# Early fetch and split of the weights at the boundary between the two layers, with the last modulation block moved into the layer-1 norm

A Trainium2 kernel in Tile, reviewed for correctness before it was run.

## The reference

~~~python
import jax, jax.numpy as jnp
from jax import lax
import numpy as np
D_MODEL = 1024
BATCH = 1
SEQ = 512
DEPTH = 2
CTX_LEN = 256
GRID_W = 64
EXPAND = 2
D_INNER = EXPAND * D_MODEL
HG_KEY_DIM = 128
HG_HEADS = D_INNER // HG_KEY_DIM
HG_VAL_DIM = D_INNER // HG_HEADS
HG_CHUNK = 64
RG_BLOCK = 256
RG_HEADS = D_INNER // RG_BLOCK
RG_CONV_W = 4
RG_C = 8.0
N_HG = (DEPTH + 1) // 2
N_RG = DEPTH // 2
EPS = 1e-6
kernel_name = 'hybrid_hgrn2_rglru_prefix_dit'
F32 = jnp.float32
def _rms(x, g):
    xf = x.astype(F32)
    return xf * lax.rsqrt(jnp.mean(xf * xf, axis=-1, keepdims=True) + EPS) * g.astype(F32)
def _heads(a):
    B, T, _ = a.shape
    return a.reshape(B, T, HG_HEADS, -1).transpose(0, 2, 1, 3)
def _hgrn2_chunk_scan(q, k, logf, v, s0):
    B, H, T, K = q.shape
    V = v.shape[-1]
    n = T // HG_CHUNK
    def chunks(a):
        return a.reshape(B, H, n, HG_CHUNK, a.shape[-1]).transpose(2, 0, 1, 3, 4)
    lower_tri = jnp.tril(jnp.ones((HG_CHUNK, HG_CHUNK), dtype=bool))[:, :, None]
    def step(S, inp):
        qc, kc, gc, vc = inp
        b = jnp.cumsum(gc, axis=2)
        diff = b[:, :, :, None, :] - b[:, :, None, :, :]
        decay = jnp.exp(jnp.where(lower_tri, diff, -jnp.inf))
        scores = jnp.einsum('bhtk,bhsk,bhtsk->bhts', qc, kc, decay)
        o = (jnp.einsum('bhts,bhsv->bhtv', scores, vc)
             + jnp.einsum('bhtk,bhkv->bhtv', qc * jnp.exp(b), S))
        b_last = b[:, :, -1:, :]
        S = (jnp.exp(b_last[:, :, 0, :])[..., None] * S
             + jnp.einsum('bhsk,bhsv->bhkv', kc * jnp.exp(b_last - b), vc))
        return S, o
    S, o = lax.scan(step, s0, (chunks(q), chunks(k), chunks(logf), chunks(v)))
    o = o.transpose(1, 2, 0, 3, 4).reshape(B, H, T, V)
    return o, S
def hgrn2_mixer(h_ctx, h_lat, w_in, lb, norm_g, w_out, need_ctx):
    def prep(hh):
        q, v, zf, zb, g = jnp.split(hh @ w_in, 5, axis=-1)
        q = jax.nn.silu(q.astype(F32))
        def forget(z):
            f = lb + (1.0 - lb) * jax.nn.sigmoid(z.astype(F32))
            return _heads(jnp.log(f)), _heads(1.0 - f)
        return _heads(q), _heads(v.astype(F32)), forget(zf), forget(zb), g
    def run(q, k, logf, v, s0, reverse):
        if reverse:
            q, k, logf, v = (jnp.flip(a, axis=2) for a in (q, k, logf, v))
        o, s = _hgrn2_chunk_scan(q, k, logf, v, s0)
        if reverse:
            o = jnp.flip(o, axis=2)
        return o, s
    def readout(o, g):
        B, H, T, V = o.shape
        o = _rms(o.transpose(0, 2, 1, 3), norm_g.reshape(H, V)).reshape(B, T, H * V)
        o = o * jax.nn.silu(g.astype(F32))
        return o.astype(w_out.dtype) @ w_out
    B = h_lat.shape[0]
    s0 = jnp.zeros((B, HG_HEADS, HG_KEY_DIM, HG_VAL_DIM), F32)
    qc, vc, (gcf, kcf), (gcb, kcb), g_c = prep(h_ctx)
    ocf, sf = run(qc, kcf, gcf, vc, s0, False)
    ocb, sb = run(qc, kcb, gcb, vc, s0, True)
    ql, vl, (glf, klf), (glb, klb), g_l = prep(h_lat)
    olf, _ = run(ql, klf, glf, vl, sf, False)
    olb, _ = run(ql, klb, glb, vl, sb, True)
    y = readout(olf + olb, g_l)
    yc = readout(ocf + ocb, g_c) if need_ctx else None
    return yc, y
def _conv_centred(xb, conv_w, conv_b):
    E = xb.shape[-1]
    y = lax.conv_general_dilated(xb, conv_w[:, None, :].astype(xb.dtype), window_strides=(1,),
                                 padding=[(2, 1)], dimension_numbers=('NWC', 'WIO', 'NWC'),
                                 feature_group_count=E)
    return y + conv_b
def _linear_scan(a, u, h0):
    def combine(l, r):
        return (l[0] * r[0], r[0] * l[1] + r[1])
    A, Bv = lax.associative_scan(combine, (a, u), axis=1)
    return A * h0[:, None, :] + Bv
def rglru_mixer(h_ctx, h_lat, w_in, conv_w, conv_b, w_a, b_a, w_x, b_x, lam, w_out, need_ctx):
    B, T, _ = h_lat.shape
    rows = T // GRID_W
    h_lat = h_lat.reshape(B, rows, GRID_W, -1).transpose(0, 2, 1, 3).reshape(B, T, -1)
    def prep(hh):
        xb, g = jnp.split(hh @ w_in, 2, axis=-1)
        return _conv_centred(xb, conv_w, conv_b).astype(F32), g
    def coeffs(xb, d):
        Bq, Tq, _ = xb.shape
        xh = xb.reshape(Bq, Tq, RG_HEADS, RG_BLOCK)
        r = jax.nn.sigmoid(jnp.einsum('bthi,hij->bthj', xh, w_a[d].astype(F32)).reshape(Bq, Tq, D_INNER)
                           + b_a[d].astype(F32))
        ig = jax.nn.sigmoid(jnp.einsum('bthi,hij->bthj', xh, w_x[d].astype(F32)).reshape(Bq, Tq, D_INNER)
                            + b_x[d].astype(F32))
        log_a = -RG_C * r * jax.nn.softplus(-lam[d].astype(F32))
        a = jnp.exp(log_a)
        u = jnp.sqrt(-jnp.expm1(2.0 * log_a)) * (ig * xb)
        return a, u
    def run(a, u, h0, reverse):
        if reverse:
            a, u = jnp.flip(a, axis=1), jnp.flip(u, axis=1)
        h = _linear_scan(a, u, h0)
        last = h[:, -1]
        if reverse:
            h = jnp.flip(h, axis=1)
        return h, last
    def readout(hsum, g):
        return (hsum * jax.nn.silu(g.astype(F32))).astype(w_out.dtype) @ w_out
    h0 = jnp.zeros((B, D_INNER), F32)
    xc, g_c = prep(h_ctx)
    ycf, hf = run(*coeffs(xc, 0), h0, False)
    ycb, hb = run(*coeffs(xc, 1), h0, True)
    xl, g_l = prep(h_lat)
    ylf, _ = run(*coeffs(xl, 0), hf, False)
    ylb, _ = run(*coeffs(xl, 1), hb, True)
    y = readout(ylf + ylb, g_l)
    y = y.reshape(B, GRID_W, rows, -1).transpose(0, 2, 1, 3).reshape(B, T, -1)
    yc = readout(ycf + ycb, g_c) if need_ctx else None
    return yc, y
def setup_inputs(seed: int = 0) -> dict:
    key = jax.random.key(seed)
    ks = jax.random.split(key, 24)
    n = jax.random.normal
    D, E = D_MODEL, D_INNER
    u = jax.random.uniform(ks[21], (N_RG, 2, E), minval=0.9, maxval=0.999)
    s = u ** (1.0 / RG_C)
    return {
        'x': n(ks[0], (BATCH, SEQ, D), F32),
        'c': n(ks[1], (BATCH, D), F32),
        'ctx': n(ks[2], (BATCH, CTX_LEN, D), F32),
        'c_ctx': n(ks[3], (D,), F32),
        'ada_w': n(ks[4], (DEPTH, D, 3 * D), F32) * (0.5 * D ** -0.5),
        'ada_b': n(ks[5], (DEPTH, 3 * D), F32) * 0.02,
        'norm_g': 1.0 + 0.02 * n(ks[6], (DEPTH, D), F32),
        'final_norm_g': 1.0 + 0.02 * n(ks[7], (D,), F32),
        'hg_w_in': n(ks[8], (N_HG, D, 5 * E), F32) * D ** -0.5,
        'hg_lower_bounds': n(ks[9], (DEPTH + 1, E), F32) * 0.5,
        'hg_norm_g': 1.0 + 0.02 * n(ks[10], (N_HG, E), F32),
        'hg_w_out': n(ks[11], (N_HG, E, D), F32) * E ** -0.5,
        'rg_w_in': n(ks[12], (N_RG, D, 2 * E), F32) * D ** -0.5,
        'rg_conv_w': n(ks[13], (N_RG, RG_CONV_W, E), F32) * RG_CONV_W ** -0.5,
        'rg_conv_b': n(ks[14], (N_RG, E), F32) * 0.02,
        'rg_w_a': n(ks[15], (N_RG, 2, RG_HEADS, RG_BLOCK, RG_BLOCK), F32) * RG_BLOCK ** -0.5,
        'rg_b_a': n(ks[16], (N_RG, 2, E), F32) * 0.02,
        'rg_w_x': n(ks[17], (N_RG, 2, RG_HEADS, RG_BLOCK, RG_BLOCK), F32) * RG_BLOCK ** -0.5,
        'rg_b_x': n(ks[18], (N_RG, 2, E), F32) * 0.02,
        'rg_lambda': jnp.log(s) - jnp.log1p(-s),
        'rg_w_out': n(ks[19], (N_RG, E, D), F32) * E ** -0.5,
    }
def reference(x, c, ctx, c_ctx, ada_w, ada_b, norm_g, final_norm_g, hg_w_in, hg_lower_bounds,
              hg_norm_g, hg_w_out, rg_w_in, rg_conv_w, rg_conv_b, rg_w_a, rg_b_a, rg_w_x, rg_b_x,
              rg_lambda, rg_w_out):
    sc = jax.nn.silu(c)
    scc = jax.nn.silu(c_ctx)
    lb_all = jnp.cumsum(jax.nn.softmax(hg_lower_bounds.astype(F32), axis=0), axis=0)
    for i in range(DEPTH):
        shift, scale, gate = jnp.split(sc @ ada_w[i] + ada_b[i], 3, axis=-1)
        shift_c, scale_c, gate_c = jnp.split(scc @ ada_w[i] + ada_b[i], 3, axis=-1)
        h = (_rms(x, norm_g[i]) * (1.0 + scale[:, None]) + shift[:, None]).astype(x.dtype)
        hc = (_rms(ctx, norm_g[i]) * (1.0 + scale_c) + shift_c).astype(ctx.dtype)
        need_ctx = i < DEPTH - 1
        j = i // 2
        if i % 2 == 0:
            yc, y = hgrn2_mixer(hc, h, hg_w_in[j], lb_all[i], hg_norm_g[j], hg_w_out[j], need_ctx)
        else:
            yc, y = rglru_mixer(hc, h, rg_w_in[j], rg_conv_w[j], rg_conv_b[j], rg_w_a[j], rg_b_a[j],
                                rg_w_x[j], rg_b_x[j], rg_lambda[j], rg_w_out[j], need_ctx)
        x = (x + gate[:, None] * y).astype(x.dtype)
        if need_ctx:
            ctx = (ctx + gate_c * yc).astype(ctx.dtype)
    return _rms(x, final_norm_g).astype(x.dtype)
_drawn_inputs = setup_inputs
def setup_inputs(seed=0):
    import zlib
    import numpy as np
    out = dict(_drawn_inputs(seed))
    spreads = {}
    factors = {'norm_g': 4.749,
     'final_norm_g': 8.62,
     'hg_lower_bounds': 8.0,
     'hg_norm_g': 8.0,
     'rg_b_a': 41.837,
     'rg_b_x': 30.854,
     'rg_conv_b': 3.24}
    for name, (base, spread) in spreads.items():
        noise = np.random.default_rng([zlib.crc32(name.encode()), seed]).standard_normal(out[name].shape)
        drawn = base * np.exp(spread * noise) if base else spread * noise
        out[name] = __import__('jax').numpy.asarray(drawn.astype(out[name].dtype))
    for name, factor in factors.items():
        out[name] = (out[name] * factor).astype(out[name].dtype)
    return out
~~~

## The kernel before

This version passed the check below.

Parts that the change does not touch are left out, as marked.

~~~python
from contextlib import ExitStack
import concourse.bass as bass
import concourse.tile as tile
from concourse import mybir
F32 = mybir.dt.float32
F32R = mybir.dt.float32r
U8 = mybir.dt.uint8
AF = mybir.ActivationFunctionType
ALU = mybir.AluOpType
PSUM = bass.MemoryType.PSUM
P = 128
CTX = 256
LAT = 512
NT = CTX + LAT
HN = NT // 2
ROWS, GW = 8, 64
DK = 8
NH = 16
NC = NT // P
NLEV = 7
NM = 5
RH = 8
EPS = 1e-6
START = ("a0 r a0 a0 w0 a1 h0 h1 w1 a1 a1 a1 f00 w2 f01 f02 a1 h2 a2 f10 f12 a2 a2 a2 f20 f22 f11 f21 a2 h3 a3 "
         "f32 f31 h4 f30 a3 a3 h5 a3 f40 a3 v f41 h6 f42 f52 f51 f50 f61 f62 h7 f60 f70 f72 f71").split()
_COLS = {}
# ... lines 27 to 31 left out
NPRM = _n
NCST = P + 4
def view(t, off, dims):
    a = t[:]
    if isinstance(a, Nothing):
        return a
    return bass.AP(tensor=a.tensor, offset=a.offset + off, ap=[a.ap[0]] + [list(d) for d in dims])
def perm(ap):
    return ap.rearrange("p (w r) -> p r w", r=ROWS)
def grid(ap):
    return ap.rearrange("p (r w) -> p r w", w=GW)
def phase(main, weight, filler, total):
    interleave(upto(main, weight), weight, filler, total)
def upto(main, weight):
    n = 0.0
    for w in main:
        if w is not None:
            n += w
            yield w
        elif n >= weight:
            return
class Nothing:
    def __call__(self, *a, **k):
        return self
    __getattr__ = __getitem__ = __call__
    def __iter__(self):
        return iter((self, self))
    def __enter__(self):
        return self
    def __exit__(self, *a):
        return False
class Weights:
    def __init__(self, tc, nc, raw, hi, lo, aps, plan, ahead):
        self.tc, self.nc, self.rp, self.hp, self.lp = tc, nc, raw, hi, lo
        self.aps, self.plan, self.ahead = aps, plan, ahead
        self.taken, self.presplit, self.urgent = [], True, 0
        self.nraw = self.nsplit = 0
        self.slots = {}
        self.raws, self.parts = {}, {}
    def load(self, upto):
        while self.nraw < min(upto, len(self.plan)):
            i = self.nraw
            kind, *key = self.plan[i]
            pl, tag, cols = (self.slots if kind == "ada" else {}).get(self.plan[i], (self.rp, "raw", 1024))
            t = pl.tile([P, cols], F32, name=f"raw{i}", tag=tag)[:, :1024]
            src = self.aps[kind]
# ... lines 78 to 82 left out
    def split(self, upto):
        while self.nsplit < min(upto, len(self.plan)):
# ... lines 85 to 89 left out
            hi, lo = [pl.tile([P, cols], F32R, name=f"{n}{i}", tag=tag)[:, :1024] for n, (pl, tag, cols) in
                      zip(("hi", "lo"), self.slots.get(self.plan[i], ((self.hp, "hi", 1024), (self.lp, "lo", 1024))))]
            r = self.raws.pop(i)
            with self.tc.high_priority(self.urgent):
                self.nc.scalar.activation(hi, r, AF.Copy)
                self.nc.vector.tensor_tensor(lo, r, hi.bitcast(F32), ALU.subtract)
            self.parts[i] = (hi, lo)
    def split_to(self, *key):
        if self.plan is not None:
            self.split(self.plan.index(key) + 1)
    def get(self, *key):
        i = len(self.taken)
        self.taken.append(key)
        if self.plan is None:
            return Nothing()
        assert self.plan[i] == key, (self.plan[i], key)
        self.load(i + 1)
        self.split(i + 1)
        self.load(i + self.ahead)
        if self.presplit and i + 1 < len(self.plan) and self.plan[i + 1][0] != "ada":
            self.split(i + 2)
        return (self.raws if key[0] == "ada" else self.parts).pop(i)
def run_all(gen):
    for _ in gen or ():
        pass
def interleave(main, weight, filler, total):
    done, n = 0.0, 0.0
    for w in main:
        n += w
        while filler is not None and done < total * min(1.0, n / weight):
            try:
                done += next(filler)
            except StopIteration:
                filler = None
    run_all(filler)
def build(tc, ins, out, plan):
    nc = tc.nc
    PE, V, A = nc.tensor, nc.vector, nc.scalar
    es = ExitStack()
    pool = lambda name, bufs=1, **k: es.enter_context(tc.tile_pool(name=name, bufs=bufs, **k))
# ... lines 130 to 133 left out
    def dtile(name):
        return dps.tile([P, 512], F32, name=name, tag="d")
    def atile(name):
        return aps.tile([P, 512], F32, name=name, tag="a")
    names = {"ada": "ada", "in": "hgw", "v": "hgv", "out": "hgo", "rin": "rgi", "gate": "rgg", "rout": "rgo"}
    W = Weights(tc, nc, rawp, hip, lop, {k: ins[n] for k, n in names.items()}, plan, 9)
    wget = W.get
    prm = one.tile([P, NPRM], F32, name="prm")
    nc.scalar.dma_start(prm, ins["prm"])
    cst = one.tile([P, NCST], F32, name="cst")
    nc.scalar.dma_start(cst, ins["cst"])
    masks = one.tile([P, NM, 32], U8, name="masks")
    ident, sel, ones_d, ones_v = cst[:, 0:P], cst[:, P:P + 2], cst[:, P + 2:P + 3], cst[:, P + 3:P + 4]
    x1 = one.tile([P, DK, NT], F32, name="x1")
    for k in range(DK):
        nc.sync.dma_start(x1[:, k], ins["x"][:, k])
    ones_r = one.tile([P, P], F32R, name="ones_r")
    A.activation(ones_r, ones_v.to_broadcast([P, P]), AF.Copy)
    def prm_(name, i=0, w=None):
        o, n = _COLS[name]
        return prm[:, o + i:o + i + (n if w is None else w)]
    epst = one.tile([P, 1], F32, name="epst")
    V.memset(epst, EPS)
    h_hi = one.tile([P, DK, NT], F32R, name="h_hi")
    h_lo = one.tile([P, DK, NT], F32R, name="h_lo")
    ada = [one.tile([P, 3, DK, 2], F32, name=f"ada{l}") for l in range(2)]
    amul = one.tile([P, DK, 2], F32, name="amul")
    sc = one.tile([P, DK, 32], F32, name="sc")
    V.memset(sc, 0.0)
    csig = one.tile([P, 16], F32, name="csig")
# ... lines 164 to 166 left out
    def ada_block(l, b):
        ps = atile(f"ada{l}_{b}")
        for j in range(4):
            w = wget("ada", l, b, j)
            half, part = divmod(j, 2)
            for g in range(4):
# ... lines 173 to 177 left out
        blk = blkp.tile([P, 512], F32, name=f"blk{l}_{b}", tag="blk")
# ... lines 179 to 195 left out
    def rstd_of(accs, ones, tag, parts, between=()):
        n = sum(parts)
        pc = atile(f"ms{tag}")
        for i, a in enumerate(accs):
            for c in range(n):
                PE.matmul(pc[:, c:c + 1], lhsT=a[c], rhs=ones, start=c == 0 and i == 0,
                          stop=c == n - 1 and i == len(accs) - 1, skip_group_check=True)
        r = one.tile([P, 8], F32, name=f"r{tag}", tag="rstd")
        A.activation(r[:, :n], pc[:, :n], AF.Sqrt, bias=epst, scale=1.0)
# ... lines 205 to 207 left out
        for m in parts:
# ... lines 209 to 213 left out
            c0 += m
        return outs
    def chunks(a, c):
        return [a[:, i:i + P] for i in range(c.start, c.stop, P)]
    def sumsq(accs, groups, tile_, k, c):
        i = [k in g for g in groups].index(True)
        if k == groups[i][0]:
            A.activation(accs[i][:, c], x1[:, k, c], AF.Square)
        else:
            t = tile_(f"sq{k}_{c.start}")[:, c]
            A.activation(t, x1[:, k, c], AF.Square)
            (nc.gpsimd if i == 0 and len(groups) == 3 else V).tensor_tensor(accs[i][:, c], accs[i][:, c], t, ALU.add)
    THREE = ((0, 1, 2, 3), (4, 5, 6), (7,))
    segs = (slice(0, CTX), slice(CTX, NT))
    lat = segs[1]
    def hchunk(l, k, i, rs, scr):
        c = segs[i]
        sh = ada[l][:, 0, k, 1 - i:2 - i]
        V.scalar_tensor_tensor(scr[:, c], x1[:, k, c], amul[:, k, 1 - i:2 - i], rs, ALU.mult, ALU.mult)
        to, src = (lambda a: a), scr[:, c]
        if l == 0 and i == 1:
            to, src = grid, perm(src)
        A.activation(to(h_hi[:, k, c]), src, AF.Identity, scale=1.0, bias=sh)
        V.scalar_tensor_tensor(to(h_lo[:, k, c]), src, sh, to(h_hi[:, k, c].bitcast(F32)), ALU.add, ALU.subtract)
    def mm3(ps, pairs, first=True, last=True, skip=False):
        n = len(pairs)
        for i, (wh, wl, xh, xl) in enumerate(pairs):
            PE.matmul(ps, lhsT=wh, rhs=xh, start=first and i == 0, stop=False, skip_group_check=skip)
            PE.matmul(ps, lhsT=wh, rhs=xl, start=False, stop=False, skip_group_check=skip)
            PE.matmul(ps, lhsT=wl, rhs=xh, start=False, stop=last and i == n - 1, skip_group_check=skip)
    def hpairs(w, c, ks=range(DK)):
        return [(w[0][:, P * k:P * k + P], w[1][:, P * k:P * k + P], h_hi[:, k, c], h_lo[:, k, c]) for k in ks]
    l0 = ExitStack()
    p0 = lambda name, bufs=1: l0.enter_context(tc.tile_pool(name=name, bufs=bufs))
    qp, kdp, tp, ap_, sp, rp = p0("qp"), p0("kdp"), p0("tp"), p0("ap"), p0("sp"), p0("rp")
    qqp, kkp, gsp, ktp, qtp = p0("qqp", 2), p0("kkp", 2), p0("gsp", 2), p0("ktp", 3), p0("qtp", 2)
    vp, tmp = p0("vp", 3), p0("tmp", 4)
    halves = (slice(0, HN), slice(HN, NT))
    st = [{} for _ in range(NH)]
    mtmp = tmp.tile([P, HN], F32, name="mtmp", tag="tmp")[:, :32 * NM]
    nc.scalar.dma_start(mtmp, ins["msk"])
    V.tensor_copy(masks, mtmp.rearrange("p (l t) -> p l t", l=NM))
    def tmpt(name):
        return tmp.tile([P, HN], F32, name=name, tag="tmp")
    def in_evac(h, ty, half, ps):
        s = st[h]
        c = halves[half]
        sg = tmpt(f"sg{h}_{ty}_{half}")
        sigmoid = A.activation(sg, ps, AF.Sigmoid)
        if ty == 0:
            V.tensor_tensor(s["q"][:, c], ps, sg, ALU.mult)
        elif ty == 3:
            V.scalar_tensor_tensor(s["gs"][:, c], ps, prm_("hg_g", h, 1), sg, ALU.mult, ALU.mult)
        else:
            f = s["T0"][:, ty - 1, c]
            V.tensor_scalar(f, sg, oml[:, h:h + 1], lbs[:, h:h + 1], ALU.mult, ALU.add)
            V.tensor_scalar(s["KK"][:, ty - 1, c], f, -1.0, 1.0, ALU.mult, ALU.add)
        return sigmoid
    def in_tiles(h, ty):
        s = st[h]
        if ty == 0:
            s["q"] = qp.tile([P, NT], F32, name=f"q{h}", tag="q")
        elif ty == 1:
            s["T0"] = tp.tile([P, 2, NT], F32, name=f"T0_{h}", tag="T0")
            s["KK"] = kkp.tile([P, 2, NT], F32, name=f"KK{h}", tag="KK")
        elif ty == 3:
            s["gs"] = gsp.tile([P, NT], F32, name=f"gs{h}", tag="gs")
    def in_item(h, ty):
        w = wget("in", h, ty)
        in_tiles(h, ty)
        for half, c in enumerate(halves):
            ps = dtile(f"in{h}_{ty}_{half}")[:, :HN]
            mm3(ps, hpairs(w, c, range(4)), last=False)
            yield 1960.0
            mm3(ps, hpairs(w, c, range(4, 8)), first=False)
            in_evac(h, ty, half, ps)
            yield 1960.0
    def v_item(g):
        for u in range(2):
            st[2 * g + u]["V"] = vp.tile([P, NC, P], F32, name=f"V{2 * g + u}", tag="V")
        pss = [dtile(f"v{g}_{b}") for b in range(3)]
        for part in range(2):
            whi, wlo = (w.rearrange("p (k e) -> p k e", k=4) for w in wget("v", g, part))
            for c in range(NC):
                t = slice(P * c, P * c + P)
                ps = pss[c // 2][:, 256 * (c % 2):256 * (c % 2) + 256]
                for k in range(4):
                    kk = 4 * part + k
                    for i, (xh, w) in enumerate(((h_hi, whi), (h_hi, wlo), (h_lo, whi))):
                        PE.matmul(ps, lhsT=xh[:, kk, t], rhs=w[:, k],
                                  start=part == 0 and k == 0 and i == 0 and c % 2 == 0,
                                  stop=part == 1 and k == 3 and i == 2 and c % 2 == 1, skip_group_check=True)
                if part == 1 and c % 2 == 1:
                    b = c // 2
                    src = pss[b].rearrange("p (c e) -> p c e", c=2)
                    for u in range(2):
                        A.activation(st[2 * g + u]["V"][:, 2 * b:2 * b + 2], src[:, :, P * u:P * u + P], AF.Copy)
                yield 1300.0
    def out_item(heads, accs=None, done=None):
        ws = [wget("out", h) for h in heads]
        gate = ada[0][:, 2]
        parts = segs if accs else halves
        order = [(d, i) for d in range(DK) for i in range(2)]
        for d, i in sorted(order, key=lambda x: x[1]) if accs else order:
            e = slice(P * d, P * d + P)
            c = parts[i]
            ps = dtile(f"o{heads[0]}_{d}_{i}")[:, :c.stop - c.start]
            mm3(ps, [(w[0][:, e], w[1][:, e], st[h]["r"][0][:, c], st[h]["r"][1][:, c]) for h, w in zip(heads, ws)])
            for j, g in enumerate(segs):
                a, b = max(c.start, g.start), min(c.stop, g.stop)
                if a < b:
                    xs = x1[:, d, a:b]
                    V.scalar_tensor_tensor(xs, ps[:, a - c.start:b - c.start], gate[:, d, 1 - j:2 - j], xs,
                                           ALU.mult, ALU.add)
            if accs:
                sumsq(accs, THREE, lambda n: ktp.tile([P, NT], F32, name=n, tag="kt"), d, c)
                if d == DK - 1:
                    done(i)
            yield 490.0 * len(heads)
    def gather(KK, kt, B):
        n = NT // (2 * B)
        A.activation(view(kt, 0, [[2 * B, n], [B, 2], [1, B]]), view(KK, 0, [[2 * B, n], [NT + B, 2], [1, B]]), AF.Copy)
    def prep(h):
        s = st[h]
        QQ = s["QQ"] = qqp.tile([P, 2, NT], F32, name=f"QQ{h}", tag="QQ")
        kd = s["kd"] = kdp.tile([P, NT], F32, name=f"kd{h}", tag="kd")
        kt = s["kt"] = ktp.tile([P, NT], F32, name=f"kt{h}_0", tag="kt")
        V.tensor_tensor(kd, s["KK"][:, 0], s["KK"][:, 1], ALU.add)
        gather(s["KK"], kt, 1)
        V.tensor_tensor(QQ[:, 0], s["q"], s["T0"][:, 1], ALU.mult)
        V.tensor_tensor(QQ[:, 1], s["q"], s["T0"][:, 0], ALU.mult)
    def hgrn(h, side):
        s = st[h]
        KK, QQ, kt = s["KK"], s["QQ"], s["kt"]
        At = ap_.tile([P, NC, P], F32, name=f"A{h}", tag="A")
        D = tmpt(f"D{h}").rearrange("p (c t) -> p c t", t=64)[:, :, :32]
        dg = atile(f"dg{h}")
        for c in range(NC):
            for g in range(4):
                t = slice(P * c + 32 * g, P * c + 32 * g + 32)
                PE.matmul(dg[32 * g:32 * g + 32, 32 * c:32 * c + 32], lhsT=s["kd"][:, t], rhs=s["q"][:, t],
                          start=c == 0, stop=c == NC - 1, skip_group_check=True, tile_position=(0, 32 * g))
        def products(l, kt, qt):
            B = 1 << l
            ps = atile(f"lv{h}_{l}")
            w = 64 if B == 64 else 32
            for c in range(NC):
                for g in range(P // w):
                    o = P * c + w * g
                    if qt is not None:
                        rhs = qt[:, o:o + w]
                    elif B < 32:
# ... lines 366 to 370 left out
                    PE.matmul(ps[w * g:w * g + w, w * c:w * c + w], lhsT=kt[:, o:o + w], rhs=rhs, start=c == 0,
                              stop=c == NC - 1, skip_group_check=True, tile_position=(0, w * g))
            return ps
        def scores(l, ps):
            w = 64 if l == 6 else 32
            psv = ps[:, :w * NC].rearrange("p (c t) -> p c t", c=NC)
            if l < 5:
                V.copy_predicated(D, masks[:, l][:, None, :].to_broadcast([P, NC, 32]), psv)
            else:
                for g in range(P // w):
# ... lines 381 to 387 left out
        T = s["T0"]
        waiting = None
        for l in range(NLEV):
            B = 1 << l
# ... lines 392 to 394 left out
            if first:
                qt = qtp.tile([P, NT], F32, name=f"qt{h}_{l}", tag="qt")
# ... lines 397 to 402 left out
            else:
                pss = [(waiting[0], products(*waiting))] if waiting else []
                pss.append((l, products(l, kt, None)))
                next(side, None)
                if l == 0:
                    A.activation(D, dg[:, :32 * NC].rearrange("p (c t) -> p c t", c=NC), AF.Copy)
            kv = view(KK, 0, [[2 * B, n], [NT + B, 2], [1, B]])
            V.tensor_tensor(kv, kv, view(T, 1, [[2, n], [m - 1, 2], [0, B]]), ALU.mult)
            if l < NLEV - 1:
                kt = ktp.tile([P, NT], F32, name=f"kt{h}_{l + 1}", tag="kt")
                gather(KK, kt, 2 * B)
            T2 = tp.tile([P, 2, n], F32, name=f"T{l + 1}_{h}", tag=f"T{l + 1}")
            V.tensor_tensor(T2, view(T, 0, [[m, 2], [2, n]]), view(T, 1, [[m, 2], [2, n]]), ALU.mult)
            qv = view(QQ, 0, [[2 * B, n], [NT + B, 2], [1, B]])
            V.tensor_tensor(qv, qv, view(T, m + 1, [[2, n], [-m - 1, 2], [0, B]]), ALU.mult)
            if not first:
                for x in pss:
                    scores(*x)
            T = T2
            yield 4.0 - 0.3 * l + (1.5 if l == 0 else 0)
        for dr, cs in ((0, (0, 1, 2)), (1, (0, 1)), (0, (3, 4)), (1, (3, 4, 5))):
            ps = atile(f"kT{h}_{dr}_{cs[0]}")
            for i, c in enumerate(cs):
                PE.matmul(ps[:, P * i:P * i + P], lhsT=KK[:, dr, P * c:P * c + P], rhs=ident, is_transpose=True,
                          start=i == 0, stop=i == len(cs) - 1, skip_group_check=True)
# ... lines 428 to 430 left out
        S = sp.tile([P, 2, NC - 1, P], F32, name=f"S{h}", tag="S")
        chain = {0: [0, 1, 2, 3, 4, 5], 1: [1, 0, 5, 4, 3, 2]}
        slot = {(dr, c): i for dr in chain for i, c in enumerate(chain[dr][1:])}
        for part in ((0, 3), (3, 5)):
            for dr in range(2):
# ... lines 436 to 448 left out
        if h == NH - 2:
            r_ = kkp.tile([P, 2, NT], F32R, name=f"r{h}", tag="KK")
            rhi, rlo = r_[:, 0], r_[:, 1]
        else:
            rhi, rlo = [rp.tile([P, NT], F32R, name=f"r{n}{h}", tag=f"r{n}{h % 2}") for n in ("hi", "lo")]
        s["r"] = (rhi, rlo)
        parts = halves if h < NH - 1 else segs
        pos, sqs = [], []
        for half, c_ in enumerate(parts):
            ps = atile(f"o{h}_{half}")
            cs = range(c_.start // P, c_.stop // P)
            pos.append(ps[:, :P * len(cs)])
            for i, c in enumerate(cs):
                t = slice(P * c, P * c + P)
                po = ps[:, P * i:P * i + P]
# ... lines 464 to 466 left out
                if c != 1:
                    ops.append((S[:, 1, slot[1, c]], QQ[:, 0, t]))
                for j, (a, b) in enumerate(ops):
                    PE.matmul(po, lhsT=a, rhs=b, start=i == 0 and j == 0, stop=c == cs[-1] and j == len(ops) - 1,
                              skip_group_check=True)
            sq = tmpt(f"sq{h}_{half}") if h < NH - 1 else ktp.tile([P, NT], F32, name=f"sq{h}_{half}", tag="kt")
# ... lines 473 to 475 left out
            if h < NH - 1:
                if half == 0:
                    shi, slo = [ktp.tile([P, NT], F32R, name=f"s{n}{h}", tag="kt") for n in ("hi", "lo")]
                A.activation(shi[:, c_], sq, AF.Copy)
                V.tensor_tensor(slo[:, c_], sq, shi[:, c_].bitcast(F32), ALU.subtract)
            yield 1.8
        if h < NH - 1:
            for half, c in enumerate(parts):
                pm = atile(f"pm{h}_{half}")[:, :HN]
                PE.matmul(pm, lhsT=ones_r, rhs=shi[:, c], start=True, stop=False)
                PE.matmul(pm, lhsT=ones_r, rhs=slo[:, c], start=False, stop=True)
                A.activation(sqs[half], pm, AF.Sqrt, bias=epst, scale=1.0)
            yield 0.5
        for half, c in enumerate(parts):
            g = s["gs"][:, c]
            if h < NH - 1:
                rs = sqs[half]
                V.reciprocal(rs, rs)
                V.tensor_tensor(rs, rs, pos[half], ALU.mult)
                V.tensor_tensor(rs, rs, g, ALU.mult)
            else:
                rs = g
                V.tensor_tensor(g, g, pos[half], ALU.mult)
                n = c.stop - c.start
                V.tensor_tensor(g, g, rstd_of([chunks(sqs[half], slice(0, n))], ones_v, f"v{half}", (n // P,))[0],
                                ALU.mult)
            if half == 0:
                A.activation(rhi[:, :CTX], rs[:, :CTX], AF.Copy)
                V.tensor_tensor(rlo[:, :CTX], rs[:, :CTX], rhi[:, :CTX].bitcast(F32), ALU.subtract)
            r0, r1 = [max(i - CTX, 0) // GW for i in (c.start, c.stop)]
            if r1:
                src = grid(rs[:, -GW * (r1 - r0):])
                A.activation(perm(rhi[:, CTX:])[:, r0:r1], src, AF.Copy)
                V.tensor_tensor(perm(rlo[:, CTX:])[:, r0:r1], src, perm(rhi[:, CTX:].bitcast(F32))[:, r0:r1],
                                ALU.subtract)
            yield 3.5
    HW = 1.5 + 28.0 - 6.3 + 1.5 + 3.0 + 3.6 + 0.5 + 7.0
    wide = [(qqp, "QQ", 2 * NT), (kkp, "KK", 2 * NT), (sp, "S", 2 * (NC - 1) * P), (qqp, "QQ", 2 * NT),
            (kkp, "KK", 2 * NT), (tp, "T0", 2 * NT)]
    for i in range(16):
        W.slots["ada", 0, i // 4, i % 4] = (rawp, "raw", 1024) if i in (10, 11) else wide[(i if i < 10 else i - 2) % 6]
    W.slots["v", 0, 0] = (wide[2], wide[0])
    acc0 = kdp.tile([P, NT], F32, name="acc0", tag="kd")
    for k in range(DK):
        sumsq([acc0], (range(DK),), lambda n: ktp.tile([P, NT], F32, name=n, tag="kt"), k, slice(0, NT))
    lbt = one.tile([P, 6, 16], F32, name="lbt")
    lbs, oml = lbt[:, 4], lbt[:, 5]
    l3 = prm_("hg_lb").rearrange("p (r h) -> p r h", r=3)
    V.tensor_tensor(lbt[:, 3], l3[:, 0], l3[:, 1], ALU.max)
    V.tensor_tensor(lbt[:, 3], lbt[:, 3], l3[:, 2], ALU.max)
    for r in range(3):
        V.tensor_tensor(lbt[:, r], l3[:, r], lbt[:, 3], ALU.subtract)
    A.activation(lbt[:, 0:3], lbt[:, 0:3], AF.Exp)
    V.tensor_tensor(lbt[:, 3], lbt[:, 0], lbt[:, 1], ALU.add)
    V.tensor_tensor(lbt[:, 3], lbt[:, 3], lbt[:, 2], ALU.add)
    V.reciprocal(lbt[:, 3], lbt[:, 3])
    V.tensor_tensor(lbs, lbt[:, 0], lbt[:, 3], ALU.mult)
    V.tensor_scalar(oml, lbs, -1.0, 1.0, ALU.mult, ALU.add)
    W.presplit = False
    rs0 = qp.tile([P, NT], F32, name="rs0", tag="q")
    blocks = [ada_block(0, b) for b in range(4)]
    wi, first = {}, {}
    for what, *n in START:
        n = [int(i) for i in n]
        if what == "a":
            next(blocks[n[0]])
        elif what == "r":
            pbs = rstd_of([chunks(acc0, slice(0, NT))], ones_d, "h0", (2, 4), (next(blocks[0]) for _ in range(2)))
            for i, pb in enumerate(pbs):
                A.activation(rs0[:, segs[i]], pb, AF.Copy)
        elif what == "h":
            scr = ktp.tile([P, NT], F32, name=f"scr0_{n[0]}", tag="kt")
            for i, c in enumerate(segs):
                hchunk(0, n[0], i, rs0[:, c] if n[0] else pbs[i], scr)
        elif what == "w":
            wi[n[0]] = wget("in", 0, n[0])
            first[n[0]] = [(dtile if n[0] < 2 else atile)(f"in0_{n[0]}_{half}")[:, :HN] for half in range(2)]
        elif what == "f":
            k, ty = n
            for ps, c in zip(first[ty], halves):
                mm3(ps, hpairs(wi[ty], c, [k]), first=k == 0, last=k == DK - 1)
        else:
            W.split_to("v", 0, 0)
    W.ahead, W.presplit, W.urgent = 3, True, 100
    for ty in range(3):
        in_tiles(0, ty)
        for half in range(2):
            evac = in_evac(0, ty, half, first[ty][half])
    spc = one.tile([P, 3, 32], F32, name="spc")
# ... lines 565 to 581 left out
    V.tensor_scalar(sp8, spt[:, 2], 8.0, None, ALU.mult)
    V.tensor_scalar(spm8, spt[:, 2], -8.0, None, ALU.mult)
    V.tensor_scalar(spm16, spt[:, 2], -16.0, None, ALU.mult)
    prep(0)
    def chain_(gens):
        for g in gens:
            yield from g
    def head_in(h):
        outs = out_item((h - 3, h - 2)) if h % 2 and h >= 3 else None
        yield from in_item(h, 0)
        yield from in_item(h, 1)
        yield from in_item(h, 2)
        prep(h)
        if h % 2 == 0:
            yield from v_item(h // 2)
        if h < NH - 1:
            yield from outs or ()
            yield from in_item(h, 3)
    def extra(h):
        if h in (1, 2):
            return [ada_block(0, 3 + h)]
        return [ada_block(1, h - 10)] if h >= 10 else []
    for h in range(NH):
        if h == 0:
            fill, total = [v_item(0), in_item(0, 3), head_in(1)], 54700.0
        elif h < NH - 1:
            fill, total = [head_in(h + 1)], 45300.0 if h < NH - 2 else 23500.0
        else:
            fill, total = [in_item(h, 3), out_item((h - 3, h - 2, h - 1))], 31400.0
        side = chain_(extra(h + 1) if h < NH - 1 else [])
        interleave(hgrn(h, side), HW, chain_(fill), total)
        run_all(side)
    accs1 = [pl.tile([P, n], F32, name=f"acc1_{i}", tag=t)[:, :NT]
             for i, (pl, t, n) in enumerate(((kdp, "kd", NT), (qp, "q", NT), (sp, "S", 2 * (NC - 1) * P)))]
    rs1 = []
    def norm1(i):
        c = segs[i]
        rs1.extend(rstd_of([chunks(a, c) for a in accs1], ones_d, f"h1_{i}", ((c.stop - c.start) // P,)))
    run_all(out_item((NH - 1,), accs1, norm1))
    W.presplit = False
    wx = [wget("rin", 0, 0, e) for e in range(2)]
    first = [[(w, dtile(f"rc{e}")[:, :CTX]) for e, w in enumerate(wx)]]
    wg = wget("rin", 0, 1, 0)
    first.append([(w, (dtile if e < 2 else atile)(f"rl{e}")) for e, w in enumerate(wx + [wg])])
    scr = [ktp.tile([P, NT], F32, name=f"scr1_{k}", tag="kt") for k in range(2)]
    for i, c in enumerate(segs):
        for k in range(DK):
            hchunk(1, k, i, rs1[i], scr[k % 2])
            for w, ps in first[i]:
                mm3(ps, hpairs(w, c, [k]), first=k == 0, last=k == DK - 1)
    W.presplit = True
    l0.close()
    l1 = ExitStack()
    p1 = lambda name, bufs=1: l1.enter_context(tc.tile_pool(name=name, bufs=bufs))
    xbp, xrp, ggp, yp = p1("xbp", 2), p1("xrp"), p1("ggp", 2), p1("yp", 2)
    cp, ap1, gwp = p1("cp", 4), p1("ap1", 2), p1("gwp", 2)
    for j in range(RH):
        for jc in range(2):
            W.slots["gate", j, jc] = ((gwp, "gwh", 1024), (gwp, "gwl", 1024))
    rt = [{} for _ in range(RH)]
    gate1 = ada[1][:, 2]
    turn = {}
    def after(*names):
        stack = ExitStack()
        for n in names:
            if n in turn:
                stack.enter_context(tc.issue_after(getattr(turn[n], "ins", turn[n])))
        return stack
    def g_evac(j, e, ps):
        s = rt[j]
        if e == 0:
            s["gs"] = ggp.tile([P, 2, LAT], F32, name=f"gg{j}", tag="gg")
# ... lines 654 to 656 left out
    def conv(j, e, i, ps):
        s = rt[j]
        if "xb" not in s:
            s["xb"] = xbp.tile([P, 2, NT], F32, name=f"xb{j}", tag="xb")
            s["xh"] = xrp.tile([P, 2, NT], F32R, name=f"xh{j}", tag="xh")
            s["xl"] = xrp.tile([P, 2, NT], F32R, name=f"xl{j}", tag="xl")
# ... lines 663 to 675 left out
        urgent.close()
    def rin(j, es):
        for x, e in es:
            w = wget("rin", j, x, e)
            for i, c in enumerate(segs):
                if x == 1 and i == 0:
                    continue
                n = c.stop - c.start
                ps = dtile(f"r{j}_{x}_{e}_{i}")[:, :n]
                mm3(ps, hpairs(w, c, range(4)), last=False)
                yield 5.1 * n
                mm3(ps, hpairs(w, c, range(4, 8)), first=False)
                if x == 1:
                    g_evac(j, e, ps)
# ... lines 690 to 692 left out
    ALL = ((1, 0), (1, 1), (0, 0), (0, 1))
    def mixer(j, groups):
        s = rt[j]
        yh = s["yh"] = yp.tile([P, 2, LAT], F32R, name=f"yh{j}", tag="yh")
        yl = s["yl"] = yp.tile([P, 2, LAT], F32R, name=f"yl{j}", tag="yl")
        comb, parts = {}, {}
        for keys in groups:
            for d, jc in keys:
                if jc not in parts:
                    parts[jc] = [w.rearrange("p (d x i e) -> p d x i e", d=2, x=2, i=2) for w in wget("gate", j, jc)]
                whi, wlo = parts[jc]
                col = 16 * d + 2 * j + jc
                R = cp.tile([P, NT], F32, name=f"R{j}_{d}_{jc}", tag="R")
                Gt = cp.tile([P, NT], F32, name=f"G{j}_{d}_{jc}", tag="G")
                T = cp.tile([P, NT], F32, name=f"T{j}_{d}_{jc}", tag="T")
                comb[d, jc] = (R, Gt, T)
                for x, (dst, b) in enumerate(((R, "b_a"), (Gt, "b_x"))):
                    for half, c in enumerate(halves):
                        ps = atile(f"gt{j}_{d}_{jc}_{x}_{half}")[:, :HN]
                        mm3(ps, [(whi[:, d, x, i], wlo[:, d, x, i], s["xh"][:, i, c], s["xl"][:, i, c])
# ... lines 713 to 718 left out
            for d, jc in keys:
                R, Gt, T = comb[d, jc]
                col = 16 * d + 2 * j + jc
                with after("sig", "gsig"):
                    A.activation(T, R, AF.Tanh, scale=sp8[:, col:col + 1])
                    A2 = ap1.tile([P, NT], F32, name=f"A{j}_{d}_{jc}", tag="A2")
# ... lines 725 to 728 left out
            for d, jc in keys:
                T = comb[d, jc][2]
# ... lines 731 to 752 left out
    def rout(j, early=400):
        s = rt[j]
        ws = [wget("rout", 2 * j + e) for e in range(2)]
        for d in range(DK):
            e = slice(P * d, P * d + P)
            ps = dtile(f"ro{j}_{d}")
            mm3(ps, [(ws[u][0][:, e], ws[u][1][:, e], s["yh"][:, u], s["yl"][:, u]) for u in range(2)])
            add_out(ps, d, early)
            yield 1300.0
# ... lines 762 to 764 left out
    g_evac(0, 0, first[1][2][1])
    run_all(rin(0, ALL[1:2]))
    for j in range(RH):
        last = j == RH - 1
        m = mixer(j, (((0, 0), (1, 0), (0, 1)), ((1, 1),)) if last else (((0, 0), (1, 0), (0, 1), (1, 1)),))
        if j < RH - 2:
            phase(m, 8.0, rin(j + 1, ALL[:2]), 10400.0)
            phase(m, 20.0, chain_([rin(j + 1, ALL[2:])] + ([rout(j - 1)] if j else [])), 26000.0 if j else 15600.0)
        elif not last:
            phase(m, 8.0, rin(j + 1, ALL[2:]), 5000.0)
            phase(m, 20.0, rout(j - 1), 10400.0)
        else:
            phase(m, 6.0, rin(j, ALL[:2]), 10400.0)
            run_all(m)
    run_all(rout(RH - 2, 0))
    j = RH - 1
    s = rt[j]
    accs2 = [cp.tile([P, NT], F32, name=f"acc2{i}", tag="R") for i in range(3)]
    ws = [wget("rout", 2 * j + e) for e in range(2)]
    def part(d, us, c):
        e = slice(P * d, P * d + P)
        return [(ws[u][0][:, e], ws[u][1][:, e], s["yh"][:, u, c], s["yl"][:, u, c]) for u in us]
    pss = []
    for d in range(DK):
        ps = (dtile if d < 4 else atile)(f"ro{j}_{d}")
        mm3(ps, part(d, (0,), slice(0, LAT)), last=d >= 5, skip=True)
# ... lines 791 to 795 left out
    fin = [[pl.tile([P, 2, NT], F32, name=f"fin{i}_{t}", tag=t)[:].rearrange("p u n -> p (u n)")[:, :4 * H]
            .rearrange("p (k n) -> p k n", k=4) for pl, t in o] for i, o in
           enumerate((((xbp, "xb"), (xbp, "xb")), ((xrp, "xh"), (xrp, "xl"))))]
    def stats(i):
        cx = slice(CTX + H * i, CTX + H * i + H)
        rsf.extend(rstd_of([chunks(a, cx) for a in accs2], ones_d, f"f{i}", (2,)))
    for i in range(2):
        c = slice(H * i, H * i + H)
        cx = slice(CTX + H * i, CTX + H * i + H)
        for d in range(DK):
# ... lines 806 to 808 left out
            sumsq(accs2, THREE, lambda n: cp.tile([P, NT], F32, name=n, tag="G"), d, cx)
            if i == 1 and d == 4:
                stats(0)
    stats(1)
    for i, rs in enumerate(rsf):
        c = slice(H * i, H * i + H)
        cx = slice(CTX + H * i, CTX + H * i + H)
        for k in range(DK):
            o = fin[i][k // 4][:, k % 4]
            V.scalar_tensor_tensor(o, x1[:, k, cx], prm_("final_g", k, 1), rs, ALU.mult, ALU.mult)
# ... lines 819 to 822 left out
    es.close()
    return W.taken
def _layout(inp):
    import numpy as np
# ... lines 827 to 831 left out
    o = {}
    o["x"] = xs.T.reshape(DK, P, NT).transpose(1, 0, 2)
    pr = {
        "c": np.stack([chan(a["c"][0]), chan(a["c_ctx"])], -1).reshape(P, 16),
# ... lines 836 to 854 left out
    o["cst"], o["msk"] = cst, msk
    w = a["ada_w"].reshape(2, DK, P, 3, 1024)
    blocks = [np.concatenate([w[:, :, :, 0, 256 * b:256 * b + 256], w[:, :, :, 1, 256 * b:256 * b + 256]], -1)
              for b in range(4)]
# ... lines 859 to 861 left out
    o["ada"] = w.transpose(0, 1, 5, 2, 4, 3, 6).reshape(2, 6, 4, P, 1024)
    w = a["hg_w_in"][0].reshape(DK, P, 5, NH, P)
    o["hgw"] = w[:, :, [0, 2, 3, 4]].transpose(3, 2, 1, 0, 4).reshape(NH, 4, P, 1024)
    w = w[:, :, 1].reshape(2, 4, P, NH // 2, 2 * P)
    o["hgv"] = w.transpose(3, 0, 2, 1, 4).reshape(NH // 2, 2, P, 1024)
    o["hgo"] = a["hg_w_out"][0].reshape(NH, P, 1024)
    w = a["rg_w_in"][0].reshape(DK, P, 2, RH, 2, P)
    o["rgi"] = w.transpose(3, 2, 4, 1, 0, 5).reshape(RH, 2, 2, P, 1024)
    w = np.stack([a["rg_w_a"][0], a["rg_w_x"][0]], 1).reshape(2, 2, RH, 2, P, 2, P)
    o["rgg"] = w.transpose(2, 5, 4, 0, 1, 3, 6).reshape(RH, 2, P, 1024)
    o["rgo"] = a["rg_w_out"][0].reshape(16, P, 1024)
    return {k: np.ascontiguousarray(v) for k, v in o.items()}
def kernel(**inputs):
    import numpy as _np
# ... lines 876 to 879 left out
    for name, a in _layout(inputs).items():
        arrays[f"in_{name}_dram"] = a
        ins[name] = nc.dram_tensor(f"in_{name}_dram", a.shape, mybir.dt.from_np(a.dtype), kind="ExternalInput").ap()
    out = nc.dram_tensor("out_0_dram", (P, DK, LAT), F32, kind="ExternalOutput").ap()
# ... lines 884 to 891 left out
~~~

## The change

The change aims to close the tensor-engine gap between the last head of layer 0 and the first projections of layer 1. The weights for `("out", 15)` and the first `rin` entry are fetched and split while head 15 is still running, those for the second right after the head loop. Their high and low parts go into layer-0 slots whose owners are finished (`QQ`, `KK`, `T0`, `S`) and into one new 1024-column tile. The context norm is delayed to the middle of the second segment, and modulation block `(1, 5)` moves from head 14 into the latent norm, so that matmuls cover the square root and reciprocal there.

~~~diff
--- before.py
+++ after.py
@@ -246,9 +246,9 @@
     l0 = ExitStack()
     p0 = lambda name, bufs=1: l0.enter_context(tc.tile_pool(name=name, bufs=bufs))
     qp, kdp, tp, ap_, sp, rp = p0("qp"), p0("kdp"), p0("tp"), p0("ap"), p0("sp"), p0("rp")
     qqp, kkp, gsp, ktp, qtp = p0("qqp", 2), p0("kkp", 2), p0("gsp", 2), p0("ktp", 3), p0("qtp", 2)
-    vp, tmp = p0("vp", 3), p0("tmp", 4)
+    vp, tmp, xwp = p0("vp", 3), p0("tmp", 4), p0("xwp")
     halves = (slice(0, HN), slice(HN, NT))
     st = [{} for _ in range(NH)]
     mtmp = tmp.tile([P, HN], F32, name="mtmp", tag="tmp")[:, :32 * NM]
     nc.scalar.dma_start(mtmp, ins["msk"])
@@ -308,10 +308,15 @@
                     src = pss[b].rearrange("p (c e) -> p c e", c=2)
                     for u in range(2):
                         A.activation(st[2 * g + u]["V"][:, 2 * b:2 * b + 2], src[:, :, P * u:P * u + P], AF.Copy)
                 yield 1300.0
+    later = {}
     def out_item(heads, accs=None, done=None):
-        ws = [wget("out", h) for h in heads]
+        ws = [later.pop("out") if "out" in later else wget("out", h) for h in heads]
+        if NH - 2 in heads:
+            W.presplit = False
+            later["out"] = wget("out", NH - 1)
+            later["rin"] = [wget("rin", 0, 0, 0)]
         gate = ada[0][:, 2]
         parts = segs if accs else halves
         order = [(d, i) for d in range(DK) for i in range(2)]
         for d, i in sorted(order, key=lambda x: x[1]) if accs else order:
@@ -326,10 +331,10 @@
                     V.scalar_tensor_tensor(xs, ps[:, a - c.start:b - c.start], gate[:, d, 1 - j:2 - j], xs,
                                            ALU.mult, ALU.add)
             if accs:
                 sumsq(accs, THREE, lambda n: ktp.tile([P, NT], F32, name=n, tag="kt"), d, c)
-                if d == DK - 1:
-                    done(i)
+                if i and d > 3:
+                    done(d)
             yield 490.0 * len(heads)
     def gather(KK, kt, B):
         n = NT // (2 * B)
         A.activation(view(kt, 0, [[2 * B, n], [B, 2], [1, B]]), view(KK, 0, [[2 * B, n], [NT + B, 2], [1, B]]), AF.Copy)
@@ -514,8 +519,11 @@
             (kkp, "KK", 2 * NT), (tp, "T0", 2 * NT)]
     for i in range(16):
         W.slots["ada", 0, i // 4, i % 4] = (rawp, "raw", 1024) if i in (10, 11) else wide[(i if i < 10 else i - 2) % 6]
     W.slots["v", 0, 0] = (wide[2], wide[0])
+    W.slots["out", NH - 1] = (wide[0], (xwp, "xw", 1024))
+    W.slots["rin", 0, 0, 0] = (wide[5], wide[1])
+    W.slots["rin", 0, 0, 1] = (wide[2], wide[0])
     acc0 = kdp.tile([P, NT], F32, name="acc0", tag="kd")
     for k in range(DK):
         sumsq([acc0], (range(DK),), lambda n: ktp.tile([P, NT], F32, name=n, tag="kt"), k, slice(0, NT))
     lbt = one.tile([P, 6, 16], F32, name="lbt")
@@ -599,9 +607,9 @@
             yield from in_item(h, 3)
     def extra(h):
         if h in (1, 2):
             return [ada_block(0, 3 + h)]
-        return [ada_block(1, h - 10)] if h >= 10 else []
+        return [ada_block(1, h - 10)] if 10 <= h < NH - 1 else []
     for h in range(NH):
         if h == 0:
             fill, total = [v_item(0), in_item(0, 3), head_in(1)], 54700.0
         elif h < NH - 1:
@@ -611,18 +619,24 @@
         side = chain_(extra(h + 1) if h < NH - 1 else [])
         interleave(hgrn(h, side), HW, chain_(fill), total)
         run_all(side)
     accs1 = [pl.tile([P, n], F32, name=f"acc1_{i}", tag=t)[:, :NT]
-             for i, (pl, t, n) in enumerate(((kdp, "kd", NT), (qp, "q", NT), (sp, "S", 2 * (NC - 1) * P)))]
+             for i, (pl, t, n) in enumerate(((kdp, "kd", NT), (qp, "q", NT), (vp, "V", NT)))]
     rs1 = []
-    def norm1(i):
+    later["rin"].extend(wget("rin", 0, x, e) for x, e in ((0, 1), (1, 0)))
+    side = ada_block(1, 5)
+    def norm1(d):
+        if d not in (4, DK - 1):
+            return
+        i = int(d > 4)
+        for _ in range(3 * i):
+            next(side)
         c = segs[i]
-        rs1.extend(rstd_of([chunks(a, c) for a in accs1], ones_d, f"h1_{i}", ((c.stop - c.start) // P,)))
+        rs1.extend(rstd_of([chunks(a, c) for a in accs1], ones_d, f"h1_{i}", ((c.stop - c.start) // P,),
+                           (next(side) for _ in range(2 * i))))
     run_all(out_item((NH - 1,), accs1, norm1))
-    W.presplit = False
-    wx = [wget("rin", 0, 0, e) for e in range(2)]
+    *wx, wg = later.pop("rin")
     first = [[(w, dtile(f"rc{e}")[:, :CTX]) for e, w in enumerate(wx)]]
-    wg = wget("rin", 0, 1, 0)
     first.append([(w, (dtile if e < 2 else atile)(f"rl{e}")) for e, w in enumerate(wx + [wg])])
     scr = [ktp.tile([P, NT], F32, name=f"scr1_{k}", tag="kt") for k in range(2)]
     for i, c in enumerate(segs):
         for k in range(DK):
~~~

## The check

The check is the build for the chip, then a run in the instruction-level simulator with its race detector on. The run must end, and the outputs must be finite and agree with the reference within bounds. The ways it can end:

A. it passes
B. a data race: two accesses to the same memory (SBUF, PSUM or DRAM) that nothing orders, a PSUM bank conflict among them
C. a semaphore race: a wait that different increments can meet, or an increment or clear that is not ordered with a wait and can change what the wait sees
D. deadlock or hang: instructions wait on each other for ever, whether the build finds the cycle, the simulator stops, or the run times out
E. NaN or inf turns up in an output or on the way
F. wrong values: finite, but they differ from the reference by more than the check allows
G. a read of memory that was never written or still holds another tile's data, or an access out of bounds
H. the build refuses the kernel: no space, an operand or instruction that the hardware rules do not allow, or a check of the builder such as low-precision accumulation
I. the chip stops the program with an error

## The review, before the run

**Weight order.** `get` asserts `self.plan[i] == key`, and the plan comes from the dry run of the same generators. The new order is in(15,3), out 12–14, out 15, rin 000, rin 001, rin 010, ada(1,5,0..3), rin 011. Only `out_item((12, 13, 14))` satisfies `NH - 2 in heads`, because `head_in(15)` never yields from its `outs`. `interleave` drains the filler, so `later["rin"]` exists before `.extend`. `*wx, wg` unpacks three entries. `load` consults `slots` only for `ada`, so the paired entries reach only `split`. Safe.

**Reused slots.** Each new tile is the last of its tag or is followed by one with a free slot.
- `QQ` (2 bufs): QQ14, QQ15, out15-hi, rin001-lo. The third needs QQ14, dead after head 14. The fourth needs QQ15, dead after head 15's output matmuls.
- `T0` (1 buf): T0_15, then rin000-hi. `T = T2` drops T0 after level 0. The filler passes its fourth 1960 only after level 2 (31400·12.6/38.8 ≈ 10200 > 7840), so the split follows the last T0 read in code order.
- `KK` (2 bufs): KK15, r14, then rin000-lo. This is the least comfortable one. The subtract is emitted before levels 3–6, while both slots are live. KK15 is freed by head 15's matmuls after the `kT` transposes and r14 by `out_item((12,13,14))`. Neither depends on rin000, and other ready Vector work may pass the waiting subtract.
- `S` (1 buf): S15, then rin001-hi, requested after the loop. `acc1_2` moved to `V` (3 bufs, 768 columns = NT), where V13's slot is free.
- `xw`: one tile, written once.

**Raw and hi/lo rotation.** Raw rin000 may stay occupied until a KK slot frees. Everything behind it in the plan is wanted only after head 15, and out 12–14 are ahead of it. `presplit` is False from that point, so nothing later is split early. No cycle.

**PSUM.** The START list and the final `ro` tiles imply four `d` and four `a` banks, eight in all. Around the norm the `a` order is ms h1_0, pb h1_0, ada1_5, ms h1_1, possibly a transpose tile, pb h1_1, rl2. At most pb h1_0, ada1_5, ms and the transpose tile are live before pb h1_1. ms and ada1_5 free themselves through their own evacuations. The interleaved ada matmuls use another bank, so their `start` cannot clear the ms bits; the Trainium skill's PSUM page limits that clearing to one bank and the written quadrants.

**Norm timing.** `order` is sorted by segment, so at `i == 1, d == 4` all eight context squares are in `accs`. At `d == 7` `sumsq` precedes `done`. `rs1` stays [context, latent]. `acc1_2` is written for each segment by the k = 7 Square before that segment's read.

**Modulation block.** START advances each block five times with no final drain, so the fifth `next` must complete it. `norm1` gives 3 + 2. `rstd_of` must consume all of `between`; that line is hidden, but the default `()` fits plain iteration, and the START call already relies on it. `extra` now stops at block 4. Block 5 feeds half of `gate1`, first read in `rout`. Shift and scale come from blocks 0–3, done earlier.

**Space.** `xwp` adds 4096 bytes per partition. The visible layer-0 pools sum to about 100352 bytes. The visible layer-1 pools, opened after `l0.close()`, sum to about 108544 and already fit. That leaves roughly 8 KiB, unless hidden layer-0 tags use it.

**Lifetime.** The `wx` matmuls all precede `l0.close()`. `wg` stays in hi/lo.

**Numerics and ordering.** The hi/lo products and sums are unchanged. Tile orders the conflicting accesses to these tiles; no hand-made semaphore is touched.

Least trust: rin000-lo in `KK`, requested while both slots are live, then the hidden consumption of `between` and the 4 KiB.

A 0.87, B 0.01, C 0.01, D 0.04, E 0.005, F 0.015, G 0.01, H 0.035, I 0.005.

Forecast: A.

## The result

The version passed the check. It also gave the right result on a Trainium2 chip.

## An earlier try

An earlier version of this change deadlocked:

~~~text
DeadlockException: Deadlock detected!
Tile lo141_12451 (needed by I-12453, InstTensorTensor from kernel.py::95) is waiting for a slot of tag 'QQ' of pool 'qqp' (bufs=2); all of that tag's slots are held by QQ15_12228, hi139_12438.
Tile S15_12711 (needed by I-12716, InstActivation from kernel.py::449) is waiting for a slot of tag 'S' of pool 'sp' (bufs=1); all of that tag's slots are held by hi141_12450.
Tile o15_0_12749 (needed by I-12750, InstMatmult from kernel.py::475) is waiting for a slot of tag 'a' of pool 'aps' (bufs=4); all of that tag's slots are held by U15_0_0_12712, U15_0_3_12737, U15_1_0_12719, U15_1_3_12742.
Tile raw145_13003 (needed by I-13004, InstDMACopy from kernel.py::80) is waiting for a slot of tag 'raw' of pool 'rawp' (bufs=3); all of that tag's slots are held by raw141_12442, raw143_12454, raw144_12460.
If the tiles on a line above must be live at the same time, raise bufs= for their tag or give some of them another tag.
  line 898, in kernel: with tile.TileContext(nc) as tc:
~~~

From that version to this one:

~~~diff
--- before.py
+++ after.py
@@ -241,19 +241,19 @@
             PE.matmul(ps, lhsT=wh, rhs=xh, start=first and i == 0, stop=False, skip_group_check=skip)
             PE.matmul(ps, lhsT=wh, rhs=xl, start=False, stop=False, skip_group_check=skip)
             PE.matmul(ps, lhsT=wl, rhs=xh, start=False, stop=last and i == n - 1, skip_group_check=skip)
     def hpairs(w, c, ks=range(DK)):
         return [(w[0][:, P * k:P * k + P], w[1][:, P * k:P * k + P], h_hi[:, k, c], h_lo[:, k, c]) for k in ks]
     l0 = ExitStack()
     p0 = lambda name, bufs=1: l0.enter_context(tc.tile_pool(name=name, bufs=bufs))
     qp, kdp, tp, ap_, sp, rp = p0("qp"), p0("kdp"), p0("tp"), p0("ap"), p0("sp"), p0("rp")
     qqp, kkp, gsp, ktp, qtp = p0("qqp", 2), p0("kkp", 2), p0("gsp", 2), p0("ktp", 3), p0("qtp", 2)
-    vp, tmp = p0("vp", 3), p0("tmp", 4)
+    vp, tmp, xwp = p0("vp", 3), p0("tmp", 4), p0("xwp")
     halves = (slice(0, HN), slice(HN, NT))
     st = [{} for _ in range(NH)]
     mtmp = tmp.tile([P, HN], F32, name="mtmp", tag="tmp")[:, :32 * NM]
     nc.scalar.dma_start(mtmp, ins["msk"])
     V.tensor_copy(masks, mtmp.rearrange("p (l t) -> p l t", l=NM))
     def tmpt(name):
         return tmp.tile([P, HN], F32, name=name, tag="tmp")
     def in_evac(h, ty, half, ps):
         s = st[h]
@@ -309,19 +309,19 @@
                     for u in range(2):
                         A.activation(st[2 * g + u]["V"][:, 2 * b:2 * b + 2], src[:, :, P * u:P * u + P], AF.Copy)
                 yield 1300.0
     later = {}
     def out_item(heads, accs=None, done=None):
         ws = [later.pop("out") if "out" in later else wget("out", h) for h in heads]
         if NH - 2 in heads:
             W.presplit = False
             later["out"] = wget("out", NH - 1)
-            later["rin"] = [wget("rin", 0, 0, 0), wget("rin", 0, 0, 1), wget("rin", 0, 1, 0)]
+            later["rin"] = [wget("rin", 0, 0, 0)]
         gate = ada[0][:, 2]
         parts = segs if accs else halves
         order = [(d, i) for d in range(DK) for i in range(2)]
         for d, i in sorted(order, key=lambda x: x[1]) if accs else order:
             e = slice(P * d, P * d + P)
             c = parts[i]
             ps = dtile(f"o{heads[0]}_{d}_{i}")[:, :c.stop - c.start]
             mm3(ps, [(w[0][:, e], w[1][:, e], st[h]["r"][0][:, c], st[h]["r"][1][:, c]) for h, w in zip(heads, ws)])
             for j, g in enumerate(segs):
@@ -514,19 +514,19 @@
                 V.tensor_tensor(perm(rlo[:, CTX:])[:, r0:r1], src, perm(rhi[:, CTX:].bitcast(F32))[:, r0:r1],
                                 ALU.subtract)
             yield 3.5
     HW = 1.5 + 28.0 - 6.3 + 1.5 + 3.0 + 3.6 + 0.5 + 7.0
     wide = [(qqp, "QQ", 2 * NT), (kkp, "KK", 2 * NT), (sp, "S", 2 * (NC - 1) * P), (qqp, "QQ", 2 * NT),
             (kkp, "KK", 2 * NT), (tp, "T0", 2 * NT)]
     for i in range(16):
         W.slots["ada", 0, i // 4, i % 4] = (rawp, "raw", 1024) if i in (10, 11) else wide[(i if i < 10 else i - 2) % 6]
     W.slots["v", 0, 0] = (wide[2], wide[0])
-    W.slots["out", NH - 1] = (wide[0], wide[1])
+    W.slots["out", NH - 1] = (wide[0], (xwp, "xw", 1024))
     W.slots["rin", 0, 0, 0] = (wide[5], wide[1])
     W.slots["rin", 0, 0, 1] = (wide[2], wide[0])
     acc0 = kdp.tile([P, NT], F32, name="acc0", tag="kd")
     for k in range(DK):
         sumsq([acc0], (range(DK),), lambda n: ktp.tile([P, NT], F32, name=n, tag="kt"), k, slice(0, NT))
     lbt = one.tile([P, 6, 16], F32, name="lbt")
     lbs, oml = lbt[:, 4], lbt[:, 5]
     l3 = prm_("hg_lb").rearrange("p (r h) -> p r h", r=3)
     V.tensor_tensor(lbt[:, 3], l3[:, 0], l3[:, 1], ALU.max)
@@ -616,18 +616,19 @@
             fill, total = [head_in(h + 1)], 45300.0 if h < NH - 2 else 23500.0
         else:
             fill, total = [in_item(h, 3), out_item((h - 3, h - 2, h - 1))], 31400.0
         side = chain_(extra(h + 1) if h < NH - 1 else [])
         interleave(hgrn(h, side), HW, chain_(fill), total)
         run_all(side)
     accs1 = [pl.tile([P, n], F32, name=f"acc1_{i}", tag=t)[:, :NT]
              for i, (pl, t, n) in enumerate(((kdp, "kd", NT), (qp, "q", NT), (vp, "V", NT)))]
     rs1 = []
+    later["rin"].extend(wget("rin", 0, x, e) for x, e in ((0, 1), (1, 0)))
     side = ada_block(1, 5)
     def norm1(d):
         if d not in (4, DK - 1):
             return
         i = int(d > 4)
         for _ in range(3 * i):
             next(side)
         c = segs[i]
         rs1.extend(rstd_of([chunks(a, c) for a in accs1], ones_d, f"h1_{i}", ((c.stop - c.start) // P,),
~~~

## Which parts matter

Each of these was run through the same check:

- the change without its part at lines 330 to 331 (from `if d == DK - 1:`) of the kernel before: was refused by the build ("IndexError: list index out of range /   line 898, in kernel: plan = build(Nothing(), Nothing(), Nothing(), None) /   line 643, in build: hchunk(1, k, i, rs1[i], scr[k % 2])")

## Why

The riskiest part is lending layer-0 slots to weights while head 15 still needs those tags. An earlier try, which deadlocked, shows one order that fails.

**`S` and `QQ`.** The slot table, `W.slots["rin", 0, 0, 1] = (wide[2], wide[0])`, puts the high part of that weight in `S` (one slot) and the low part in `QQ` (two slots). In the earlier try this weight was fetched in `out_item((12, 13, 14))`.

- That filler is reached only after level 2 of head 15: the target is 31400·12.6/38.8 ≈ 10197, against 7840 from `in_item`. `prep(15)`, which made `QQ15`, is earlier in code, and the line `S = sp.tile(...)` for head 15 is later.
- `hi141` was therefore first written before `S15` and took the only `S` slot.
- `lo141`, the third claim on `QQ`, waited for `QQ15` or `hi139`. `QQ15` is read by head 15's output matmuls, which also read `S15`. `hi139` has its last reads in the last `out_item`, after head 15.
- `S15` waited for `hi141`, which the subtract that fills `lo141` and later matmuls still had to read. The cycle closes.

The waits on `aps` and `rawp` in the message are consistent with consequences of this stall.

Of the `rin` entries, the version that passed takes and splits only `("rin", 0, 0, 0)` in the filler. The line `later["rin"].extend(...)` stands after the head loop. In code order `S15` now precedes the high part, and every reader of `QQ15` precedes the low part. Neither slot has to come back from something that waits for the newcomer.

**`T0` and `KK`.** The high part of `("rin", 0, 0, 0)` goes to `T0`. The visible reads of `T0` end at `T = T2` in level 0, before the fetch. Its low part waits for `KK15` or `r14`. The first is freed by head 15's later work, the second by `out_item((12, 13, 14))`, and neither reads the waiting tile.

**`xw`.** The earlier try put the low part of `("out", 15)` in `KK`; the new pool removes that claim. The deadlock message lists no wait for `KK`, so whether the new tile was needed is not settled. No run that moves only the fetch is shown.

**`acc1_2`.** It moved from `S` to `V`. Had it stayed, `acc1_2` would be first written after the high part took the only `S` slot. The matmuls that free that slot need the norm computed from `acc1_2`. By this reading the build would find a cycle; no run of it is shown.

**The norm callback.** `if i and d > 3: done(d)` and `if d not in (4, DK - 1): return` form one contract. Leaving out the first gave `IndexError: list index out of range` at `rs1[i]`: `norm1` then received only 0 and 1, returned both times, and `rs1` stayed empty. With both, the calls at 4 and 7 append context and then latent. All context squares are already summed, because `order` is sorted by segment.

**Modulation block.** `norm1(7)` advances `side` three times and hands two steps to `rstd_of`, five in all, as START gives each block. The lines that consume `between` are left out; the right values support them. Removing block 5 from `extra` keeps it from being issued twice.

**Space and banks.** The build accepted the extra 4096 bytes per partition, and the four `a` banks sufficed.

The evidence does not settle how much slack remains, nor whether the change is faster.

## On a chip

A simulator pass by itself may leave open how close the chip's table-driven `Sqrt` in `rstd_of` comes to the reference, because the Trainium skill's page "ScalarE: Activation LUTs" gives that function a loose error budget; the run on a Trainium2 chip came out right. Whether the tensor-engine gap really closed is not answered by either result, and no timing is shown.

## The review in hindsight

The forecast was right. The step that decided it is "`S` (1 buf): S15, then rin001-hi, requested after the loop", together with "The fourth needs QQ15, dead after head 15's output matmuls". That is the order the earlier try lacked, and the earlier try deadlocked through those two tags. The count that places the filler's fetch after level 2 is also correct, and the four `a` banks it inferred are confirmed by the deadlock message.

One stated reason does not hold, though its conclusion does: `head_in(15)` keeps `out_item((12, 13))`, which lacks head 14, so `NH - 2 in heads` would be false there even if it ran. The ranking holds for this version, since the low part in `KK` is requested while both slots are live. The review passed over `S` in one clause and did not ask what the same request would do inside the head. `S` has one slot, and head 15's output matmuls read `S` and `QQ` together. Those lines show that a split placed ahead of `S15`'s first write would make `S15` and the low part wait for each other. The review also noted that `acc1_2` moved to `V` without saying that leaving it on `S` appears to close a second cycle.

## What to carry to other kernels

When a prefetched tile borrows the slot of another phase, place its first write in code order against the last owner's first write and last read, for every tag it takes. If a prefetch takes two tags, check that the owner of the second can finish without a tile that still needs the first; a one-slot tag taken early is one way to close a cycle. When a callback's condition and argument change, check both sides together: with only one side changed here, the norm list stayed empty and the build stopped.
